# A change to a kernel

A Trainium2 kernel in raw Bass. Each change is traced through the code before it is run; then its result is given, and at the end why.

## The inputs

From the reference program:

~~~python
D_MODEL = 1024
BATCH = 1
SEQ = 1024
DEPTH = 2
DEC_BATCH = 8
DEC_SEQ = 4
PAST_LEN = 4096
PAGE_SIZE = 128
N_META = 16
N_AB = (DEPTH + 1) // 2
N_POOL = DEPTH // 2
H_A = 8
Q_LORA = 384
KV_LORA = 256
NOPE_DIM = 64
ROPE_DIM = 32
V_DIM = 64
ROPE_BASE = 10000.0
Q_BLOCK = 128
SM_SCALE = (NOPE_DIM + ROPE_DIM) ** -0.5
H_B = 8
N_B = 64
D_B = H_B * N_B
DECAY_LORA = 64
AAA_LORA = 64
GATE_LORA = 160
RWKV_IN = 3 * D_B + DECAY_LORA + AAA_LORA + GATE_LORA
MLA_IN = Q_LORA + KV_LORA + ROPE_DIM
N_IN = MLA_IN + RWKV_IN
D_MIX = H_A * V_DIM + D_B
GN_EPS = 64e-5
POOL_WINDOWS = (2, 4, 8, 16)
N_POOL_GROUPS = 4
POOL_GC = D_MODEL // N_POOL_GROUPS
W_MAX = 16
D_FF = 4 * D_MODEL
RMS_EPS = 1e-6
kernel_name = 'hybrid_mla_rwkv7_pool_step'
~~~

The reference program's inputs, by name, type and shape:

~~~text
x_prompt: float32 [1, 1024, 1024]
x_sample: float32 [8, 4, 1024]
cache_ckv: float32 [1, 320, 128, 256]
cache_kpe: float32 [1, 320, 128, 32]
page_table: int32 [8, 32]
state_wkv: float32 [1, 8, 8, 64, 64]
state_shift: float32 [1, 8, 1824]
state_pool: float32 [1, 8, 15, 1024]
meta_tokens: float32 [16, 1024]
g_mix_pre: float32 [2, 1024]
g_mix_post: float32 [2, 1024]
g_ffn_pre: float32 [2, 1024]
g_ffn_post: float32 [2, 1024]
w_in: float32 [1, 1024, 2496]
g_q: float32 [1, 384]
w_uq: float32 [1, 384, 768]
g_kv: float32 [1, 256]
w_uk: float32 [1, 256, 8, 64]
w_uv: float32 [1, 256, 8, 64]
mu_shift: float32 [1, 1824]
w0: float32 [1, 512]
w2: float32 [1, 64, 512]
a0: float32 [1, 512]
a2: float32 [1, 64, 512]
g2: float32 [1, 160, 512]
k_k: float32 [1, 512]
k_a: float32 [1, 512]
r_k: float32 [1, 8, 64]
ln_w: float32 [1, 512]
ln_b: float32 [1, 512]
w_out: float32 [1, 1024, 1024]
w_pool: float32 [1, 4, 256, 256]
pool_scale: float32 [1, 1024]
w_up: float32 [2, 1024, 4096]
w_down: float32 [2, 4096, 1024]
~~~

## The kernel

This version passes the check below. Parts that the changes do not touch are left out, as marked.

~~~python
from contextlib import ExitStack
import numpy as np
import concourse.bass as bass
from concourse import mybir
from concourse.alu_op_type import AluOpType as ALU
F32 = mybir.dt.float32
F32R = mybir.dt.float32r
ACT = mybir.ActivationFunctionType
AX = mybir.AxisListType
P = 128
D = 1024
KC = D // P
N_META, SEQ = 16, 1024
NP = N_META + SEQ
DB, DS = 8, 4
NS = DB * DS
PAD = 16
S0 = NP + PAD
TP = S0 + NS
# ... lines 20 to 23 left out
CW = 358
# ... lines 25 to 29 left out
    at, c = CTILES[n]
# ... lines 31 to 34 left out
H, HD, PAIRS = 8, 64, 4
# ... lines 36 to 43 left out
Z_Q, Z_KV, Z_PE, Z_R, Z_K, Z_V, Z_WA, Z_G, NZ = 0, 3, 5, 6, 10, 14, 18, 19, 20
N_FB = 8
SLABS = N_FB * 8
# ... lines 47 to 62 left out
NCONST, LATE = _at, CONSTS["ones"][0]
def constants():
    c = np.zeros((P, NCONST), np.float32)
    def put(name, a):
        at, n = CONSTS[name]
# ... lines 68 to 83 left out
    head = np.arange(P)[:, None] // HD
# ... lines 85 to 106 left out
        self.sem = ctx.enter_context(nc.semaphore(name))
        self.base = 0
    def at(self, n):
        return self.base + n
# ... lines 111 to 114 left out
        self.engine, self.counter, self.start, self.n = engine, counter, 0, 0
# ... lines 116 to 120 left out
        self.before, self.length = self.start + self.n, length
# ... lines 122 to 127 left out
def build(nc, io, stop_after=99):
    with ExitStack() as top:
        Program(nc, io, top).emit(stop_after)
class Program:
    def __init__(self, nc, io, top):
        self.nc, self.io, self.top = nc, io, top
        self.vec = self.sb(top, "vec", [P, NVEC])
        self.late = self.sb(top, "late_const", [P, NCONST - LATE])
        self.ps = top.enter_context(nc.psum_tensor("ps", [P, 8, 512], F32))
        self.counters, self.retired = {}, []
    def sb(self, ctx, name, shape, dt=F32, side="left"):
        return ctx.enter_context(self.nc.sbuf_tensor(name, shape, dt, side=side))
    def counter(self, name):
        if name not in self.counters:
            self.counters[name] = self.retired.pop() if self.retired else Counter(self.nc, self.top, name)
        return self.counters[name]
# ... lines 144 to 146 left out
        at = VECS[name][0] + k
        return self.vec[:, at:at + n]
    def c(self, name, rows=slice(0, P), lo=0, hi=None):
        at, n = CONSTS[name]
        of, at = (self.late, at - LATE) if at >= LATE else (self.const, at)
# ... lines 152 to 156 left out
    def project(self, z, h, last, shift, diff, w2a2):
        nc, ps, io = self.nc, self.ps, self.io
# ... lines 159 to 161 left out
        landed = [self.counter(f"slab_in{r}") for r in range(2)]
        x_in = [self.counter(f"x_in{n}") for n in range(3)]
# ... lines 164 to 170 left out
        with ExitStack() as ctx:
            raw = self.sb(ctx, "in_raw", [P, 2, KC, P])
            ring = [self.sb(ctx, f"in_split{r}", [P, 2, KC, P], F32R) for r in range(2)]
            sq = self.sb(ctx, "in_sq", [P, KC, CW])
            rstd = self.sb(ctx, "in_rstd", [P, TC])
            r4 = self.sb(ctx, "in_r4", [P, QUART])
            with nc.Block() as block:
                @block.sync
                def _(sp):
                    def slab(m):
                        if m >= 2:
                            sp.wait_ge(g["slab_tails"].sem, g["slab_tails"].at(m - 1))
                        sp.dma_start(raw[:, m % 2, :, :], io["w_in"][m:m + 1].rearrange("a p k m -> p (a k) m")).then_inc(landed[m % 2].sem, 16)
                    def x_tile(n):
                        at, c = CTILES[n]
                        sp.dma_start(x0[:, :, at:at + c], io["xc"][:, :, at:at + c]).then_inc(x_in[n].sem, 16)
# ... lines 187 to 219 left out
                        pe.wait_ge(g["slab_tails"].sem, g["slab_tails"].at(m + 1))
                        for n, (at, c) in enumerate(CTILES):
                            if m >= 2:
                                pe.wait_ge(g["emptied"].sem, g["emptied"].at(tiles_before(m - 2, n)))
# ... lines 224 to 227 left out
                            last_mm.then_inc(g["product"].sem, 1)
# ... lines 229 to 235 left out
                def _(act):
                    def head(m):
                        r = m % 2
                        act.wait_ge(landed[r].sem, landed[r].at(16 * (m // 2 + 1)))
                        if m >= 2:
                            act.wait_ge(g["product"].sem, g["product"].at(tiles_before(m - 2, 2)))
                        nc.scalar.copy(ring[r][:, 0, :, :], raw[:, r, :, :]).then_inc(g["slab_heads"].sem, 1)
# ... lines 243 to 247 left out
                    def squares(j):
                        kind, n = JOBS[j]
                        at, c = CTILES[n]
                        if j:
                            act.wait_ge(g["summed"].sem, g["summed"].at(j))
                        if kind == "pre":
                            end = nc.scalar.activation(sq[:, :, 0:c], x0[:, :, at:at + c], ACT.Square)
                        else:
                            first, chunks = FIRST[kind], CHUNKS[kind]
                            act.wait_ge(g["emptied"].sem, g["emptied"].at(tiles_before(first + chunks - 1, n)))
                            for zc, tc, w in parts(n):
                                end = nc.scalar.activation(sq[:, 0:chunks, tc:tc + w], z[:, first:first + chunks, zc:zc + w], ACT.Square)
                        end.then_inc(g["squared"].sem, 1)
# ... lines 261 to 291 left out
                        pool.wait_ge(g["slab_heads"].sem, g["slab_heads"].at(m + 1))
                        nc.gpsimd.tensor_tensor(ring[r][:, 1, :, :], raw[:, r, :, :], ring[r][:, 0, :, :].bitcast(F32), ALU.subtract).then_inc(g["slab_tails"].sem, 1)
                @block.vector
                def _(dve):
# ... lines 296 to 322 left out
                        dve.wait_ge(g["product"].sem, g["product"].at(tiles_before(m, n)))
                        for zc, tc, w in parts(n):
                            end = tt(z[:, m, zc:zc + w], ps[:, 3 * (m % 2) + n, tc:tc + w], rstd[:, at + tc:at + tc + w], ALU.mult)
                        end.then_inc(g["emptied"].sem, 1)
# ... lines 327 to 339 left out
                    for m in range(NZ):
# ... lines 341 to 354 left out
                        dve.wait_ge(g["emptied"].sem, g["emptied"].at(tiles_before(m, 2)))
                        if m == Z_PE:
                            tail = slice(32, 64)
# ... lines 358 to 369 left out
    def rwkv(self, z, last, w2a2, pair_w):
        nc, ps, io = self.nc, self.ps, self.io
# ... lines 372 to 387 left out
        def wide(i):
            return P if i < B_FULL else HD
# ... lines 390 to 397 left out
        with ExitStack() as ctx:
            def sb(name, shape):
                return self.sb(ctx, "rw_" + name, shape)
# ... lines 401 to 411 left out
            MK, MB = sb("MK", [P, 2, PAIRS, 2, CH]), sb("MB", [P, 2, PAIRS, 2, CH])
            X, BT, PM = sb("X", [P, 2, 2, PAIRS, CH]), sb("BT", [P, LEVELS, 2, PAIRS, CH]), sb("PM", [P, 2, PAIRS, CH])
            TT, eye_end = sb("TT", [P, 4, PAIRS, HD]), sb("eye_end", [P, 4, PAIRS, HD])
            S = sb("S", [P, 4, PAIRS, HD])
# ... lines 416 to 439 left out
            with nc.Block() as block:
# ... lines 441 to 452 left out
                def _(pe):
# ... lines 454 to 501 left out
                    def turn(i):
# ... lines 503 to 583 left out
                        def step_inside(js):
                            for p in range(PAIRS):
                                for n in range(2):
                                    for j in js:
                                        for e in range(2):
                                            h = 2 * p + e
                                            of, by = ((kt[row(j), h, :], vt[row(j), h, :]), (bt[row(j), h, :], wg[row(j), e, p, 0:HD]))[n]
                                            mm(ps[rr(e), 4 + j, HD * p:HD * p + HD], of, by, start=(p == 0 and n == 0), stop=False)
                        def y_inside(pairs):
                            for p in pairs:
                                for e in range(2):
                                    for n in range(2):
                                        for j in groups(i):
                                            of, by = ((MK[row(j), e, p, 1, :], vt[row(j), 2 * p + e, :]), (MB[row(j), e, p, 1, :], wg[row(j), e, p, 0:HD]))[n]
# ... lines 598 to 695 left out
                def _(act):
                    wait = waits(act)
                    copy, activation = nc.scalar.copy, nc.scalar.activation
                    def lora_in(n):
                        w, cols = wide(n), slice(n * P, n * P + wide(n))
# ... lines 701 to 704 left out
                    def gate_th(i):
                        w, cols = wide(i), slice(i * P, i * P + wide(i))
# ... lines 707 to 809 left out
                    act.wait_ge(g["halved"].sem, g["halved"].at(1))
# ... lines 811 to 826 left out
                def _(dve):
# ... lines 828 to 830 left out
                    tt, stt, ts = nc.vector.tensor_tensor, nc.vector.scalar_tensor_tensor, nc.vector.tensor_scalar
# ... lines 832 to 986 left out
                    dve.wait_ge(g["halved"].sem, g["halved"].at(1))
# ... lines 988 to 1004 left out
                def _(pool):
# ... lines 1006 to 1008 left out
                    tt, ts = nc.gpsimd.tensor_tensor, nc.gpsimd.tensor_scalar
# ... lines 1010 to 1095 left out
    def prompt_attention(self, z, w, qsn, qpe, kps):
        nc, ps, io = self.nc, self.ps, self.io
# ... lines 1098 to 1101 left out
        NB, SLOTS = len(ORDER), 3
# ... lines 1103 to 1153 left out
        with ExitStack() as ctx:
            def sb(name, shape, dt=F32):
                return self.sb(ctx, "pa_" + name, shape, dt)
# ... lines 1157 to 1167 left out
            with nc.Block() as block:
# ... lines 1169 to 1179 left out
                def _(pe):
# ... lines 1181 to 1217 left out
                    def scores(s):
# ... lines 1219 to 1229 left out
                        before = P * (b - 1)
# ... lines 1231 to 1275 left out
                def _(act):
# ... lines 1277 to 1314 left out
                    def exp(s):
# ... lines 1316 to 1318 left out
                        cols = P * b + (N_META if b < 8 else 0)
# ... lines 1320 to 1354 left out
                def _(dve):
# ... lines 1356 to 1365 left out
                    def neg_max(s):
# ... lines 1367 to 1369 left out
                        cols = P * b + (N_META if b < 8 else 0)
# ... lines 1371 to 1420 left out
    def sample_attention(self, z, qsn, qpe, kps):
        nc, ps, io = self.nc, self.ps, self.io
# ... lines 1423 to 1428 left out
        SLOTS = 8
# ... lines 1430 to 1434 left out
        with ExitStack() as ctx:
            def sb(name, shape, dt=F32):
                return self.sb(ctx, "sa_" + name, shape, dt)
            C = sb("C", [P, SLOTS, STEP, ROW])
# ... lines 1439 to 1485 left out
            with nc.Block() as block:
# ... lines 1487 to 1501 left out
                def _(pe):
                    mm = nc.tensor.matmul
                    ident = self.c("ident")
                    def turn(unit):
# ... lines 1506 to 1510 left out
                        if kind == "c":
# ... lines 1512 to 1514 left out
                            rows_in = C[:, t % SLOTS, :, :].rearrange("p j r -> p (j r)")
# ... lines 1516 to 1620 left out
                def place(copy, c, i, n, row):
                    to = qx[row:row + 32, c, n, :, :]
                    if i == 8:
                        return copy(to, qpe[:, :, :, :].rearrange("p b h t -> p b (h t)"))
                    return copy(to, qlat[32 * (i % 4):32 * (i % 4) + 32, i // 4, :, :])
# ... lines 1626 to 1661 left out
                def _(dve):
# ... lines 1663 to 1694 left out
                    tt(l[0:QR, :], l[0:QR, :], ln[:, :], ALU.add).then_inc(g["l_done"].sem, 1)
# ... lines 1696 to 1700 left out
                    tt(parts, turned, mT[:, :].unsqueeze(1).to_broadcast(over), ALU.subtract).then_inc(g["spread"].sem, 1)
                    dve.wait_ge(g["w_exp"].sem, g["w_exp"].at(1))
                    link(tt(wl[:, :], dT[:, :], ps[0:DB, 0, P:2 * P], ALU.mult))
                    link(nc.vector.tensor_reduce(rT[:, :], wl[:, :].rearrange("b (c q) -> b q c", c=4), AX.X, ALU.add))
# ... lines 1705 to 1713 left out
                g[n].passed(events)
            for n in ("ml_turn", "spread", "w_exp", "w_norm", "w_turn", "w_sel", "olat_prod", "olat_done", "sa_o", "sa_out"):
                g[n].passed(1)
            for arrived, pages in zip(pages_in, LANES):
                for one in arrived:
# ... lines 1719 to 1730 stand in the diff
        OUT_SLOTS = 3 * KC
        FIRST = {p: SLABS * n for n, p in enumerate(PASSES)}
        N_SLABS = SLABS * len(PASSES)
        KEPT = WMAX - 1
        def place(i):
            layer, group = PASSES[i // SLABS]
            return layer, group, i % SLABS // SL, i % SL
        products, uses = [], {}
        last_on_bank = {}
        for i in range(N_SLABS):
            layer, group, fb, r = place(i)
            uses[i] = []
            for half in range(1 if r < UP else 2):
                for at, n in enumerate(GROUPS[group]):
# ... lines 1745 to 1748 left out
        number = {key: q for q, key in enumerate(products)}
        ups = [(i, n) for i, half, n in products if i % SL < UP]
        up_number = {key: e for e, key in enumerate(ups)}
        def done_slab(i):
            return 1 + max(q for q, *_ in uses[i])
# ... lines 1754 to 1756 left out
        MIX0 = {t: KC * (t + 1) for t in range(3)}
# ... lines 1758 to 1772 left out
        def cols(t):
            at, c = CTILES[t]
            return slice(at, at + c)
        def wide(t):
            return CTILES[t][1]
        own = [NP - CTILES[t][0] if t == 2 else wide(t) for t in range(3)]
        CHUNK = 4 * TP
        with ExitStack() as ctx:
            def sb(name, shape, dt=F32, scope=ctx):
                return self.sb(scope, "ds_" + name, shape, dt)
            def shared(name, size, *uses):
                made = []
                for use in uses:
                    with ExitStack() as one:
                        made.append(use(lambda *a: sb(*a, scope=one)))
                sb(name, [P, size // 4])
                return made
            def h_tile(t):
                return lambda new: new(f"h{t}", [P, 2, KC, wide(t)], F32R)
            def pool_tiles(t):
                def use(new):
                    L = KEPT + own[t]
                    made = [new(f"ext{t}", [P, KC, L]), new(f"wa{t}", [P, 2, L]), new(f"wb{t}", [P, 2, L])]
                    if t == 2:
                        made.append(new("full", [P, KC, DB, KEPT + DS]))
                    return made
                return use
            def squares(n):
                def use(new):
# ... lines 1802 to 1846 stand in the diff
                            sp.dma_start(full[:, :, :, 0:KEPT], io["pool_rows"]).then_inc(g["rows_in"].sem, 16)
                        if i == FIRST[1, 0] + 23:
                            sp.wait_ge(g["h_one"].sem, g["h_one"].at(3 * KC))
                            sp.dma_start(io["pool_p"], ext[2][:, :, own[2]:own[2] + KEPT]).then_inc(g["pool_out"].sem, 16)
                            sp.dma_start(io["pool_s"], full[:, :, :, DS:KEPT + DS]).then_inc(g["pool_out"].sem, 16)
                    for t in range(2):
                        sp.wait_ge(g["x_new"].sem, g["x_new"].at(KC * POST_NUMBER[LAST(t)] + KC))
                        sp.dma_start(io["y"][:, :, cols(t)], x[:, :, cols(t)]).then_inc(g["stored"].sem, 16)
                    for pair in range(KC // 2):
                        sp.wait_ge(g["x_new"].sem, g["x_new"].at(KC * POST_NUMBER[LAST(2)] + pair + 1))
                        sp.wait_ge(g["x_late"].sem, g["x_late"].at(pair + 1))
                        sp.dma_start(io["y"][:, 2 * pair:2 * pair + 2, cols(2)], x[:, 2 * pair:2 * pair + 2, cols(2)]).then_inc(g["stored"].sem, 16)
                    sp.wait_ge(g["pool_out"].sem, g["pool_out"].at(32))
                    sp.wait_ge(g["stored"].sem, g["stored"].at(96))
                @block.tensor
                def _(pe):
                    mm = nc.tensor.matmul
                    def sums(j, part):
                        if by_pool(j):
                            pe.wait_ge(g["added"].sem, g["added"].at(added_at(j, 3)))
                            for q, at, c in quarters(wide(tile_of(j))):
                                end = mm(ps[32 * q:32 * q + 32, 6, 0:c], self.c("ones", hi=32), sq[0][:, 0, at:at + c], start=True, stop=True)
# ... lines 1869 to 1884 left out
                        pe.wait_ge(g["pooled"].sem, g["pooled"].at(4 * t + grp + 1))
                        if t or grp:
                            pe.wait_ge(g["pool_y"].sem, g["pool_y"].at(4 * t + grp))
# ... lines 1888 to 1890 left out
                        end.then_inc(g["pool_prod"].sem, 1)
                    def chains(slot):
# ... lines 1893 to 1904 left out
                        for t, start in BETWEEN.items():
# ... lines 1906 to 1914 left out
                            elif o in (13, 15, 17, 19):
                                if o == 13 and t == 0:
                                    pe.wait_ge(g["pool_in"].sem, g["pool_in"].at(16))
# ... lines 1918 to 1926 left out
                        for t, start in ENDING.items():
                            ending(t, slot - start)
                    def ending(t, o):
                        if o in (0, 1):
                            sums(LAST(t), 2 * o)
                            sums(LAST(t), 2 * o + 1)
                        elif o == 2:
# ... lines 1934 to 1952 stand in the diff
                                pe.wait_ge(g["emptied"].sem, g["emptied"].at(before + 1))
                            if r < UP:
                                if fb == 0 and r == 0:
                                    pe.wait_ge(g["h_tail"].sem, g["h_tail"].at(KC * (PREPARED[layer, n] + 1)))
                                for k in range(KC):
                                    end = self.three_passes(ps[:, bank, 0:c], split[i % 2], k, slice(0, P), h[n], k, 0, c, k == 0, k == KC - 1)
                                end.then_inc(g["product"].sem, 1)
# ... lines 1960 to 1962 left out
                            for k in range(UP - 1 if r == UP else UP):
                                end = self.three_passes(ps[:, bank, 0:c], split[i % 2], UP * half + k, slice(0, P), u, k, u_cols(n).start, c, k == 0, k == UP - 1)
                            if r > UP:
                                end.then_inc(g["product"].sem, 1)
                        if r == UP:
                            for q, half, n, bank, before in uses[i]:
                                if half == 0:
                                    pe.wait_ge(g["u_tail"].sem, g["u_tail"].at(up_number[i - 1, n] + 1))
                                self.three_passes(ps[:, bank, 0:wide(n)], split[i % 2], UP * half + UP - 1, slice(0, P), u, UP - 1, u_cols(n).start, wide(n),
                                                  False, True).then_inc(g["product"].sem, 1)
                        if i >= N_SLABS - 3:
                            sums(LAST(2), i - N_SLABS + 3)
                        chains(OUT_SLOTS + i)
                    sums(LAST(2), 3)
# ... lines 1977 to 1987 stand in the diff
                            if by_pool(j):
                                act.wait_ge(g["added"].sem, g["added"].at(added_at(j, part - 1)))
                            else:
                                act.wait_ge(g["summed"].sem, g["summed"].at(events[j] + part - 1))
                        if by_pool(j) and part:
                            nc.scalar.activation(sq[1][:, :, 0:wide(t)], src[:, 2 * part:2 * part + 2, cols(t)], ACT.Square).then_inc(g["squared"].sem, 1)
                            return
                        nc.scalar.activation(sq[part % 2][:, :, 0:wide(t)], src[:, 2 * part:2 * part + 2, cols(t)], ACT.Square).then_inc(g["squared"].sem, 1)
# ... lines 1996 to 2002 left out
                    def heads(layer, t, j, ks):
                        for k in ks:
                            x_ready(j, k)
                            nc.scalar.activation(h[t][:, 0, k, :], x[:, k, cols(t)], ACT.Copy, scale=self.v("g_ffn_pre", KC * layer + k)).then_inc(g["h_head"].sem, 1)
                    def pool_evacuate(t, grp):
                        act.wait_ge(g["pool_prod"].sem, g["pool_prod"].at(4 * t + grp + 1))
                        for half in range(2):
                            end = nc.scalar.activation(y[:, 2 * grp + half, cols(t)], ps[:, 4 + half, 0:wide(t)], ACT.Copy, scale=self.v("pool_scale", 2 * grp + half))
                        end.then_inc(g["pool_y"].sem, 1)
                    def chains(slot):
                        for t, start in MIX0.items():
                            o = slot - start
                            if o in (0, 1):
                                if o == 0:
                                    act.wait_ge(g["out_done"].sem, g["out_done"].at(KC * (t + 1)))
# ... lines 2018 to 2027 left out
                        for t, start in BETWEEN.items():
                            o = slot - start
                            if o in (0, 1):
                                if o == 0:
                                    act.wait_ge(g["emptied"].sem, g["emptied"].at(done_slab(FIRST[0, t // 2] + SLABS - 1)))
# ... lines 2033 to 2043 left out
                            elif o in (15, 17, 19, 21):
                                act.wait_ge(g["pool_y"].sem, g["pool_y"].at(4 * t + (o - 15) // 2 + 1))
# ... lines 2046 to 2048 left out
                            elif 25 <= o < 29:
                                if o == 25 and t == 2:
                                    act.wait_ge(g["pool_out"].sem, g["pool_out"].at(32))
# ... lines 2052 to 2055 left out
                        for t, start in ENDING.items():
                            ending(t, slot - start)
                    def ending(t, o):
                        if o in (0, 1):
                            if o == 0:
                                act.wait_ge(g["emptied"].sem, g["emptied"].at(done_slab(FIRST[1, t // 2] + SLABS - 1)))
                            square(LAST(t), 2 * o, y)
# ... lines 2063 to 2079 stand in the diff
                                e = up_number[i, n]
                                act.wait_ge(g["emptied"].sem, g["emptied"].at(number[i, 0, n] + 1))
                                nc.scalar.activation(rl[:, e % 2, 0:wide(n)], rl[:, e % 2, 0:wide(n)], ACT.Square).then_inc(g["u_squared"].sem, 1)
                                act.wait_ge(g["u_squared"].sem, g["u_squared"].at(e + 1))
                                nc.scalar.copy(u[:, 0, r, u_cols(n)], rl[:, e % 2, 0:wide(n)]).then_inc(g["u_head"].sem, 1)
                    for part in range(4):
                        act.wait_ge(g["emptied"].sem, g["emptied"].at(done_slab(N_SLABS - 4 + part)))
                        square(LAST(2), part, y)
                    root(LAST(2))
# ... lines 2089 to 2094 stand in the diff
                            pool.wait_ge(g["squared"].sem, g["squared"].at(4 * j + part + 1))
                            if part:
                                pool.wait_ge(g["added"].sem, g["added"].at(added_at(j, part - 1)))
                                add(sq[1][:, 0, 0:c], sq[1][:, 0, 0:c], sq[1][:, 1, 0:c], ALU.add).then_inc(g["added"].sem, 1)
                                pool.wait_ge(g["added"].sem, g["added"].at(added_at(j, part) - 1))
                            with_part = sq[1][:, 0, 0:c] if part else sq[0][:, 1, 0:c]
                            add(sq[0][:, 0, 0:c], sq[0][:, 0, 0:c], with_part, ALU.add).then_inc(g["added"].sem, 1)
                    n = POST_NUMBER[LAST(2)]
                    for k in range(1, KC, 2):
                        pool.wait_ge(g["scaled"].sem, g["scaled"].at(KC * n + k + 1))
                        add(x[:, k, cols(2)], x[:, k, cols(2)], y[:, k, cols(2)], ALU.add).then_inc(g["x_late"].sem, 1)
                @block.vector
                def _(dve):
# ... lines 2108 to 2116 stand in the diff
                    def post(j, gain, first, ks):
                        t, n = tile_of(j), POST_NUMBER[j]
                        dve.wait_ge(g["spread"].sem, g["spread"].at(j + 1))
                        for k in ks:
                            end = stt(out=y[:, k, cols(t)], in0=y[:, k, cols(t)], scalar=self.v(gain, first + k), in1=ps[:, 7, 0:wide(t)], op0=ALU.mult, op1=ALU.mult)
# ... lines 2122 to 2125 left out
                        for k in ks:
# ... lines 2127 to 2129 left out
                            tt(x[:, k, cols(t)], x[:, k, cols(t)], y[:, k, cols(t)], ALU.add).then_inc(g["x_new"].sem, 1)
                    def keep_rate(j):
                        t = tile_of(j)
                        dve.wait_ge(g["spread"].sem, g["spread"].at(j + 1))
                        copy(rstd[:, cols(t)], ps[:, 7, 0:wide(t)]).then_inc(g["applied"].sem, 1)
                        dve.wait_ge(g["applied"].sem, g["applied"].at(j + 1))
                    def tails(layer, t, ks):
                        for k in ks:
                            dve.wait_ge(g["h_head"].sem, g["h_head"].at(KC * PREPARED[layer, t] + k + 1))
                            stt(out=h[t][:, 1, k, :], in0=x[:, k, cols(t)], scalar=self.v("g_ffn_pre", KC * layer + k), in1=h[t][:, 0, k, :].bitcast(F32),
                                op0=ALU.mult, op1=ALU.subtract).then_inc(g["h_tail"].sem, 1)
                    def h_one(t, ks):
# ... lines 2142 to 2148 left out
                        if t == 2 and 0 in ks:
                            dve.wait_ge(g["rows_in"].sem, g["rows_in"].at(16))
# ... lines 2151 to 2157 left out
                            end.then_inc(g["h_one"].sem, 1)
                        if KC - 1 in ks:
                            dve.wait_ge(g["h_one"].sem, g["h_one"].at(KC * (t + 1)))
# ... lines 2161 to 2163 left out
                    def window_sums(t, grp):
                        ks, L = slice(2 * grp, 2 * grp + 2), KEPT + own[t]
                        dve.wait_ge(g["h_one"].sem, g["h_one"].at(KC * t + 2 * grp + 2))
                        if t or grp:
                            dve.wait_ge(g["pooled"].sem, g["pooled"].at(4 * t + grp))
                        src, to, other = ext[t][:, ks, :], wa[t], wb[t]
                        ssrc, sto, sother = full[:, ks], sa[:, :, :, :], sbb[:, :, :, :]
                        for step in range(grp + 1):
# ... lines 2172 to 2174 left out
                            if t == 2:
                                for k in range(2):
                                    end = tt(sto[:, k, :, lo:], ssrc[:, k, :, lo:], ssrc[:, k, :, lo - shift:KEPT + DS - shift], ALU.add)
# ... lines 2178 to 2181 left out
                    def pool(t, grp, src, ssrc):
                        w, ks, at = WINDOWS[grp], slice(2 * grp, 2 * grp + 2), CTILES[t][0]
                        skip = 16 if t == 0 else 0
                        if skip:
                            ramp = self.c("ramp", lo=16 * grp, hi=16 * grp + 16).unsqueeze(1).to_broadcast([P, 2, 16])
                            link(tt(y[:, ks, 0:16], src[:, :, KEPT:KEPT + 16], ramp, ALU.mult))
                            link(tt(y[:, ks, 0:16], y[:, ks, 0:16], ext[t][:, ks, KEPT:KEPT + 16], ALU.subtract))
                        if t == 2:
                            for k in range(2):
                                stt(out=y[:, 2 * grp + k, NP:TC].rearrange("p (b t) -> p b t", b=DB), in0=ssrc[:, k, :, KEPT:],
                                    scalar=1.0 / w, in1=full[:, 2 * grp + k, :, KEPT:], op0=ALU.mult, op1=ALU.subtract)
                        stt(out=y[:, ks, at + skip:at + own[t]], in0=src[:, :, KEPT + skip:], scalar=1.0 / w, in1=ext[t][:, ks, KEPT + skip:],
                            op0=ALU.mult, op1=ALU.subtract).then_inc(g["pooled"].sem, 1)
                    windows = {}
                    def chains(slot):
                        for t, start in MIX0.items():
                            o = slot - start
# ... lines 2199 to 2207 stand in the diff
                                invert(FFN0(t))
                            elif o == 7:
                                keep_rate(FFN0(t))
                        for t, start in BETWEEN.items():
                            o = slot - start
# ... lines 2213 to 2226 left out
                            if 11 <= o < 15:
                                h_one(t, range(2 * (o - 11), 2 * (o - 11) + 2))
# ... lines 2229 to 2233 left out
                                tails(1, t, range(2 * (o - 25), 2 * (o - 25) + 2))
                        for t, start in ENDING.items():
                            ending(t, slot - start)
                    def ending(t, o):
                        if o == 2:
# ... lines 2239 to 2251 stand in the diff
                            dve.wait_ge(g["product"].sem, g["product"].at(q + 1))
                            if r < UP:
                                e = up_number[i, n]
                                if e >= 2:
                                    dve.wait_ge(g["u_tail"].sem, g["u_tail"].at(e - 1))
                                stt(out=rl[:, e % 2, 0:c], in0=ps[:, bank, 0:c], scalar=0.0, in1=rstd[:, cols(n)], op0=ALU.max, op1=ALU.mult).then_inc(g["emptied"].sem, 1)
                                continue
                            m = 2 * (r - UP) + half
                            if fb == 0:
                                copy(y[:, m, cols(n)], ps[:, bank, 0:c]).then_inc(g["emptied"].sem, 1)
                            else:
                                tt(y[:, m, cols(n)], y[:, m, cols(n)], ps[:, bank, 0:c], ALU.add).then_inc(g["emptied"].sem, 1)
                        if r < UP:
                            for n in GROUPS[group]:
                                e = up_number[i, n]
                                dve.wait_ge(g["u_head"].sem, g["u_head"].at(e + 1))
                                tt(u[:, 1, r, u_cols(n)], rl[:, e % 2, 0:wide(n)], u[:, 0, r, u_cols(n)].bitcast(F32), ALU.subtract).then_inc(g["u_tail"].sem, 1)
                        elif r == SL - 1:
                            dve.wait_ge(g["emptied"].sem, g["emptied"].at(done_slab(i)))
                    for o in range(2, 7):
                        ending(2, o)
                    dve.wait_ge(g["x_new"].sem, g["x_new"].at(KC * len(POSTS) - KC // 2))
                    chain.close()
    def emit(self, stop_after):
# ... lines 2276 to 2281 stand in the diff
            last = self.sb(mix, "last", [P, 15, 1 + DB])
            w2a2 = self.sb(mix, "w2a2", [P, D_B])
            with ExitStack() as inner:
                h = self.sb(inner, "h0", [P, 2, KC, TC], F32R, side="right")
                shift = self.sb(inner, "shift_rows", [P, 15, DB], side="right")
                diff = self.sb(inner, "diff", [P, 1, TP], side="right")
# ... lines 2288 to 2305 left out
def lay_out(i):
    f = {k: np.asarray(a) for k, a in i.items()}
    out = {}
    def cols(a):
        return a.reshape(-1, P).T
# ... lines 2311 to 2327 left out
    for layer in range(2):
        for fb in range(N_FB):
# ... lines 2330 to 2335 left out
        at, n = VECS[name]
# ... lines 2337 to 2341 left out
    tail = np.zeros(P, np.float32)
# ... lines 2343 to 2351 left out
    for name, of in (("lnw", "ln_w"), ("lnb", "ln_b")):
# ... lines 2353 to 2375 left out
def kernel(**inputs):
# ... lines 2377 to 2380 left out
    io = {k: nc.dram_tensor(k + "_dram", a.shape, mybir.dt.from_np(a.dtype), kind="ExternalInput").ap() for k, a in arrays.items()}
    for k, shape in OUTS.items():
        io[k] = nc.dram_tensor(k + "_dram", shape, F32, kind="ExternalOutput").ap()
# ... lines 2384 to 2402 left out
~~~

## The check

Each version is built for the chip and then run in the instruction-level simulator with its race detector on. The run must end, and the outputs must be finite and agree with the reference within bounds. A version can fail by a data race, a semaphore race, a deadlock, NaN or inf, wrong values, a read of memory that it has not written, or a refusal by the build. The simulator fills memory that was never written with NaN and refuses most reads of bytes that still belong to an earlier tile.

## Change 1, to the kernel above

~~~diff
--- before.py
+++ after.py
@@ -1719,12 +1719,13 @@
                     one.passed(16 * len(pages) * STEPS // SLOTS)
     def dense(self, z):
         nc, ps, io = self.nc, self.ps, self.io
-        names = ("x_in", "pool_in", "rows_in", "pool_out", "stored", "out_prod", "out_done", "slab_heads", "slab_tails", "product", "emptied",
+        names = ("pool_in", "rows_in", "pool_out", "stored", "out_prod", "out_done", "slab_heads", "slab_tails", "product", "emptied",
                  "u_squared", "u_head", "u_tail", "h_head", "h_tail", "squared", "summed", "root", "inverse", "spread", "applied", "scaled", "x_new",
-                 "added", "x_late", "h_one", "pooled", "pool_prod", "pool_y")
+                 "added", "x_late", "h_one", "pooled", "pool_prod", "pool_y",
+                 "z_head", "z_tail", "z_tail_pool")
         g = {n: self.counter(n) for n in names}
         landed = [self.counter(f"slab_in{r}") for r in range(2)]
-        wout_in = [self.counter(f"wout_in{m}") for m in range(KC)]
+        x_in = [self.counter(f"x_in{t}_of_dense") for t in range(3)]
         GROUPS = ((0, 1), (2,))
         PASSES = [(layer, group) for layer in range(2) for group in range(2)]
         UP, SL = 4, 8
@@ -1802,45 +1803,47 @@
                     new(f"under_sq{n}", [P, 16 * CW])
                     return new(f"sq{n}", [P, 2, CW])
                 return use
-            def w_out(names, room=None):
-                return lambda new: [new(f"wout{m}", [P, KC, P]) for m in names]
+            def z_first(new):
+                return new("zh0", [P, KC, wide(0)], F32R), new("zl0", [P, KC, wide(0)], F32R)
+            def z_part(name, ts):
+                return lambda new: [new(f"{name}{t}", [P, KC, wide(t)], F32R) for t in ts]
             def middle(new):
                 return new("u", [P, 2, UP, 2 * CW], F32R), new("w_pool", [P, 4, 2, 2 * P]), new("rl", [P, 2, CW])
             h, pools, sq = [None] * 3, [None] * 3, [None] * 2
             h[0], pools[0], sq[0] = shared("zone0", 6 * CHUNK, h_tile(0), pool_tiles(0), squares(0))
-            (u, wp, rl), = shared("zone1", 8 * CHUNK, middle)
-            h[1], pools[1], sq[1] = shared("zone2", 6 * CHUNK, h_tile(1), pool_tiles(1), squares(1))
+            (u, wp, rl), later_tails = shared("zone1", 8 * CHUNK, middle, z_part("zl", (1, 2)))
+            h[1], pools[1], sq[1], (zh0, zl0) = shared("zone2", 6 * CHUNK, h_tile(1), pool_tiles(1), squares(1), z_first)
             x, y = sb("x", [P, KC, TC]), sb("y", [P, KC, TC])
-            h[2], pools[2], first_slabs = shared("zone3", 4 * 16 * CW, h_tile(2), pool_tiles(2), w_out(range(5)))
-            raws, (seventh,) = shared("zone4", 4 * 2 * KC * P, lambda new: [new(f"raw{r}", [P, KC, P]) for r in range(2)],
-                                      lambda new: [new("under_wout", [P, KC, P]), new("wout7", [P, KC, P])][1:])
-            (ring0,), = shared("zone5", 4 * 2 * KC * P, lambda new: [new("split0", [P, 2, KC, P], F32R)])
-            (ring1,), more_slabs = shared("zone6", 4 * 2 * KC * P, lambda new: [new("split1", [P, 2, KC, P], F32R)], w_out((5, 6)))
-            split = [ring0, ring1]
-            wout = first_slabs + more_slabs + [seventh]
+            h[2], pools[2], later_heads = shared("zone3", 4 * 16 * CW, h_tile(2), pool_tiles(2), z_part("zh", (1, 2)))
+            raws, = shared("zone4", 4 * 2 * KC * P, lambda new: [new(f"raw{r}", [P, KC, P]) for r in range(2)])
+            split = [sb(f"split{r}", [P, 2, KC, P], F32R) for r in range(2)]
+            zh, zl = [zh0] + later_heads, [zl0] + later_tails
             rstd, r4, carry = sb("rstd", [P, TC]), sb("r4", [P, QUART]), sb("carry", [P, KC, KEPT])
             sa, sbb = (sb(n, [P, 2, DB, KEPT + DS]) for n in ("sa", "sb"))
             ext, wa, wb = ([one[n] for one in pools] for n in range(3))
             full = pools[2][3]
+            def z_rows(k, t):
+                return z[:, (Z_K + k if k < PAIRS else Z_R + k - PAIRS), cols(t)]
             def u_cols(n):
                 return slice(0, wide(n)) if n != 1 else slice(CW, CW + wide(1))
             with nc.Block() as block:
                 @block.sync
                 def _(sp):
-                    def slab(i):
-                        layer, group, fb, r = place(i)
-                        if i >= 2:
-                            sp.wait_ge(g["slab_tails"].sem, g["slab_tails"].at(i - 1))
-                        of = io["w_mlp"][layer * SLABS + fb * SL + r:layer * SLABS + fb * SL + r + 1]
-                        sp.dma_start(raws[i % 2][:, :, :], of.rearrange("a p k m -> p (a k) m")).then_inc(landed[i % 2].sem, 16)
-                    for m in range(KC):
-                        sp.dma_start(wout[m][:, :, :], io["w_out"][m:m + 1].rearrange("a p k m -> p (a k) m")).then_inc(wout_in[m].sem, 16)
-                    sp.dma_start(x[:, :, :], io["xc"]).then_inc(g["x_in"].sem, 16)
-                    slab(0)
-                    sp.wait_ge(g["out_prod"].sem, g["out_prod"].at(OUT_SLOTS))
-                    for i in range(1, N_SLABS):
-                        slab(i)
+                    def slab(n):
+                        if n >= 2:
+                            sp.wait_ge(g["slab_tails"].sem, g["slab_tails"].at(n - 1))
+                        if n < OUT_SLOTS:
+                            of = io["w_out"][n % KC:n % KC + 1]
+                        else:
+                            layer, group, fb, r = place(n - OUT_SLOTS)
+                            of = io["w_mlp"][layer * SLABS + fb * SL + r:layer * SLABS + fb * SL + r + 1]
+                        sp.dma_start(raws[n % 2][:, :, :], of.rearrange("a p k m -> p (a k) m")).then_inc(landed[n % 2].sem, 16)
+                    for n in range(OUT_SLOTS):
+                        slab(n)
+                    for i in range(N_SLABS):
+                        slab(OUT_SLOTS + i)
                         if i == 2:
+                            sp.wait_ge(g["out_prod"].sem, g["out_prod"].at(OUT_SLOTS))
                             sp.dma_start(wp[:, :, :, :], io["w_pool"]).then_inc(g["pool_in"].sem, 16)
                         if i == FIRST[1, 0] + 1:
                             sp.wait_ge(g["product"].sem, g["product"].at(done_slab(FIRST[1, 0] - 1)))
@@ -1934,19 +1937,23 @@
                             spread(LAST(t))
                     for slot in range(OUT_SLOTS):
                         t, m = divmod(slot, KC)
-                        if t == 0:
-                            pe.wait_ge(wout_in[m].sem, wout_in[m].at(16))
+                        pe.wait_ge(g["slab_tails"].sem, g["slab_tails"].at(slot + 1))
                         if slot >= 2:
                             pe.wait_ge(g["out_done"].sem, g["out_done"].at(slot - 1))
                         for k in range(KC):
-                            end = mm(ps[:, slot % 2, 0:wide(t)], wout[m][:, k, :], z[:, (Z_K + k if k < PAIRS else Z_R + k - PAIRS), cols(t)], start=(k == 0), stop=(k == KC - 1))
+                            if m == 0:
+                                done, before = (g["z_tail"], 0) if t == 0 else (g["z_tail_pool"], KC * (t - 1))
+                                pe.wait_ge(done.sem, done.at(before + k + 1))
+                            head, rest = zh[t][:, k, :], zl[t][:, k, :]
+                            for n, (a, by) in enumerate(((0, head), (0, rest), (1, head))):
+                                end = mm(ps[:, slot % 2, 0:wide(t)], split[slot % 2][:, a, k, :], by, start=(k == 0 and n == 0), stop=(k == KC - 1 and n == 2))
                         end.then_inc(g["out_prod"].sem, 1)
                         chains(slot)
                     pe.wait_ge(g["out_done"].sem, g["out_done"].at(OUT_SLOTS))
                     for i in range(N_SLABS):
                         layer, group, fb, r = place(i)
                         ready = PREPARED[layer, 0]
-                        pe.wait_ge(g["slab_tails"].sem, g["slab_tails"].at(i + 1))
+                        pe.wait_ge(g["slab_tails"].sem, g["slab_tails"].at(OUT_SLOTS + i + 1))
                         for q, half, n, bank, before in uses[i]:
                             c = wide(n)
                             if before is not None:
@@ -1977,11 +1984,15 @@
                     spread(LAST(2))
                 @block.scalar
                 def _(act):
-                    def head(i):
-                        act.wait_ge(landed[i % 2].sem, landed[i % 2].at(16 * (i // 2 + 1)))
-                        if i >= 2:
-                            act.wait_ge(g["product"].sem, g["product"].at(done_slab(i - 2)))
-                        nc.scalar.copy(split[i % 2][:, 0, :, :], raws[i % 2][:, :, :]).then_inc(g["slab_heads"].sem, 1)
+                    def head(n):
+                        act.wait_ge(landed[n % 2].sem, landed[n % 2].at(16 * (n // 2 + 1)))
+                        if n >= OUT_SLOTS + 2:
+                            act.wait_ge(g["product"].sem, g["product"].at(done_slab(n - OUT_SLOTS - 2)))
+                        elif n >= 2:
+                            act.wait_ge(g["out_prod"].sem, g["out_prod"].at(n - 1))
+                        nc.scalar.copy(split[n % 2][:, 0, :, :], raws[n % 2][:, :, :]).then_inc(g["slab_heads"].sem, 1)
+                    def z_head(t, k):
+                        nc.scalar.copy(zh[t][:, k, :], z_rows(k, t)).then_inc(g["z_head"].sem, 1)
                     def square(j, part, src):
                         t = tile_of(j)
                         if part >= 2:
@@ -2063,17 +2074,22 @@
                             square(LAST(t), 2 * o + 1, y)
                         elif o == 2:
                             root(LAST(t))
+                    head(0)
+                    for k in range(KC):
+                        z_head(0, k)
+                    head(1)
                     for slot in range(OUT_SLOTS):
                         t, m = divmod(slot, KC)
-                        if slot == 12:
-                            head(0)
                         chains(slot)
+                        if t < 2:
+                            z_head(t + 1, m)
                         act.wait_ge(g["out_prod"].sem, g["out_prod"].at(slot + 1))
                         nc.scalar.copy(y[:, m, cols(t)], ps[:, slot % 2, 0:wide(t)]).then_inc(g["out_done"].sem, 1)
+                        head(slot + 2)
                     for i in range(N_SLABS):
                         layer, group, fb, r = place(i)
-                        if i + 1 < N_SLABS:
-                            head(i + 1)
+                        if 1 < i + 1 < N_SLABS:
+                            head(OUT_SLOTS + i + 1)
                         chains(OUT_SLOTS + i)
                         if r < UP:
                             for n in GROUPS[group]:
@@ -2089,6 +2105,13 @@
                 @block.gpsimd
                 def _(pool):
                     add = nc.gpsimd.tensor_tensor
+                    for n in range(OUT_SLOTS):
+                        t, k = divmod(n, KC)
+                        pool.wait_ge(g["slab_tails"].sem, g["slab_tails"].at(n + 1))
+                        pool.dma_start(x[:, k, cols(t)], io["xc"][:, k, cols(t)]).then_inc(x_in[t].sem, 16)
+                        if t < 2:
+                            pool.wait_ge(g["z_head"].sem, g["z_head"].at(KC + n + 1))
+                            add(zl[t + 1][:, k, :], z_rows(k, t + 1), zh[t + 1][:, k, :].bitcast(F32), ALU.subtract).then_inc(g["z_tail_pool"].sem, 1)
                     for j in range(6, 18):
                         c = wide(tile_of(j))
                         for part in range(4):
@@ -2108,9 +2131,9 @@
                     chain = Chain(dve, self.counter("dve_own"))
                     link = chain.link
                     tt, stt, copy = nc.vector.tensor_tensor, nc.vector.scalar_tensor_tensor, nc.vector.tensor_copy
-                    def tail(i):
-                        dve.wait_ge(g["slab_heads"].sem, g["slab_heads"].at(i + 1))
-                        tt(split[i % 2][:, 1, :, :], raws[i % 2][:, :, :], split[i % 2][:, 0, :, :].bitcast(F32), ALU.subtract).then_inc(g["slab_tails"].sem, 1)
+                    def tail(n):
+                        dve.wait_ge(g["slab_heads"].sem, g["slab_heads"].at(n + 1))
+                        tt(split[n % 2][:, 1, :, :], raws[n % 2][:, :, :], split[n % 2][:, 0, :, :].bitcast(F32), ALU.subtract).then_inc(g["slab_tails"].sem, 1)
                     def invert(j):
                         dve.wait_ge(g["root"].sem, g["root"].at(j + 1))
                         nc.vector.reciprocal(r4[:, :], r4[:, :]).then_inc(g["inverse"].sem, 1)
@@ -2199,9 +2222,13 @@
                             if o == 2:
                                 invert(POST0(t))
                             elif o in (3, 4):
-                                if t == 0 and o == 3:
-                                    dve.wait_ge(g["x_in"].sem, g["x_in"].at(16))
+                                if o == 3:
+                                    dve.wait_ge(x_in[t].sem, x_in[t].at(16 * KC))
                                 post(POST0(t), "g_mix_post", 0, range(4 * (o - 3), 4 * (o - 3) + 4))
+                        if slot < OUT_SLOTS:
+                            tail(slot + 2)
+                        for t, start in MIX0.items():
+                            o = slot - start
                             if o in (4, 5):
                                 tails(0, t, range(4 * (o - 4), 4 * (o - 4) + 4))
                             elif o == 6:
@@ -2239,13 +2266,17 @@
                             invert(LAST(t))
                         elif 3 <= o < 7:
                             post(LAST(t), "g_ffn_post", KC, range(2 * (o - 3), 2 * (o - 3) + 2))
+                    tail(0)
+                    for k in range(KC):
+                        dve.wait_ge(g["z_head"].sem, g["z_head"].at(k + 1))
+                        tt(zl[0][:, k, :], z_rows(k, 0), zh[0][:, k, :].bitcast(F32), ALU.subtract).then_inc(g["z_tail"].sem, 1)
+                    tail(1)
                     for slot in range(OUT_SLOTS):
                         chains(slot)
-                    tail(0)
                     for i in range(N_SLABS):
                         layer, group, fb, r = place(i)
-                        if i + 1 < N_SLABS:
-                            tail(i + 1)
+                        if 1 < i + 1 < N_SLABS:
+                            tail(OUT_SLOTS + i + 1)
                         chains(OUT_SLOTS + i)
                         for q, half, n, bank, before in uses[i]:
                             c = wide(n)
@@ -2276,6 +2307,8 @@
         for lane in range(2):
             for r in range(8):
                 self.counter(f"pages_in{lane}_{r}")
+        for t in range(3):
+            self.counter(f"x_in{t}_of_dense")
         with ExitStack() as mix:
             z = self.sb(mix, "z", [P, NZ, TP])
             self.const = self.sb(mix, "const", [P, LATE])
~~~

### Trace

1. Hunks in order.
 - Names: drops `x_in` and `wout_in`, adds `z_head`, `z_tail`, `z_tail_pool` and three `x_in{t}_of_dense`.
 - Zones: `zh0`/`zl0` go under zone2, `zl1`/`zl2` under zone1, `zh1`/`zh2` under zone3. `wout` goes; `raws` and `split` become plain.
 - SP: w_out slabs 0..23 are streamed through `raws`, MLP slabs become 24+i, and the `wp` load waits on `out_prod`.
 - PE: three F32R products per k into bank `slot % 2`.
 - ACT: `head(n)` renumbered, `z_head` added.
 - Pool: x loads by DMA, plus the z tails of tiles 1 and 2.
 - DVE: `tail(n)`, `x_in[t]`, tails placed inside `chains`, z tail of tile 0.
 - emit: the three x counters are made early.

2. Do the new tiles fit? TP = 1040+16+32 = 1088, so CHUNK = 4352 bytes. Tile widths do not exceed CW = 358.
 - `zh0`+`zl0` = 2·8·358·4 = 22912 at most, against zone2's 26112.
 - `zl1`+`zl2` is at most 22912, against zone1's 34816.
 - `zh1`+`zh2` is at most 22912, and zone3 is 4·16·358 = 22912.
 Each tile is 32·width bytes, so 32-byte padding adds nothing. The `split` pair and `raws` keep 8192 bytes each, as the old zones had. The total does not grow.

3. Does `sq[1]`, written early, overlap `zh0`/`zl0`? `squares` first takes `new(f"under_sq{n}", [P, 16 * CW])`, so sq1 begins at byte 22912 of zone2, at or beyond the end of `zl0`. No overlap.

4. Does the unpacking match? `raws, = shared(...)` gets a one-element list. `(u, wp, rl), later_tails` gets two results. zone2 has four uses and four targets, the last a pair. `zh = [zh0] + later_heads` has three entries. `w_out`'s users are all replaced in the printed lines.

5. Slab pipeline, first trips. SP issues slabs 0 and 1 freely. Slab 2 waits `slab_tails` 1, and `tail(0)` itself waited for `head(0)`, so both readers of raw0 are done. ACT runs `head(0)`, eight `z_head(0,k)`, `head(1)`. DVE runs `tail(0)`, eight z tails each waiting `z_head` k+1, then `tail(1)`. PE slot 0 waits `slab_tails` 1 and then `z_tail` 1..8. Nothing in that prefix needs PE, so slot 0 starts.

6. Middle trip, slot 9. PE needs `slab_tails` 10 (`tail(9)`, DVE slot 7) and `out_done` 8 (ACT slot 7). At the end of its slot 9, ACT runs `head(11)`, which waits `out_prod` 10: slot 9 was the last reader of split1, so the overwrite is ordered. DVE `tail(11)` follows `slab_heads` 12.

7. Last trips. ACT slots 22 and 23 make heads 24 and 25 after `out_prod` 23 and 24; DVE makes tails 24 and 25. In the MLP loop `1 < i + 1` skips i = 0 and starts with slab 26 at i = 1. `head(26)` takes the first branch, `done_slab(0)`, which is slab 24's use of split0. PE slab i waits `slab_tails` 24+i+1. With 24 even, n%2 equals i%2, and `landed` at 16·(n//2+1) continues from 12 slabs per lane. i = 254 makes slab 279, the last one, so every index appears once.

8. Can the added DVE-to-PE dependence close a cycle inside `chains`? In slot s DVE waits for ACT's `head(s+2)`, at the end of ACT's slot s, which needs PE's slot-s matmuls; those need `tail(s)` from DVE slot s-2.
 Slot 10 (t=0, o=2): `invert` comes before `tail(12)` and needs ACT's root, and PE still has `tail(10)` and `tail(11)` ahead.
 Slots 11 and 12: `post`, which raises `x_new`, stands before the tail, so ACT chains waiting for `x_new` are released before DVE waits for ACT's head.
 Slot 12's `tails(0, t, ...)`, waiting for `h_head`, stands after the tail. Slot 14's `invert(FFN0)` stands after `tail(16)`, which needs PE's slot-14 matmuls and ACT's slot 14, not PE's slot-14 chains.
 The exact ACT and PE offsets for FFN0 are left out. In the printed ending pattern, squares and sums precede root, root precedes invert, and invert precedes spread. With that shape no cycle appears.

9. Pool progress. For n = 7 it waits `slab_tails` 8 (DVE slot 5) and `z_head` 16 (ACT slot 7, issued before ACT waits for slot 7's product). PE slot 8 needs `z_tail_pool` 1..8, available then. For n = 15 the waits are `slab_tails` 16 (slot 13) and `z_head` 24 (slot 15); PE slot 16 needs 9..16. n = 23 needs `slab_tails` 24 from DVE slot 21, and x tile 2 is first wanted at slot 27. No wait on Pool leads back to itself.

10. Are the x loads counted safely? Eight DMAs per tile share `x_in[t]`, and the only wait is the full 16·8 = 128. The Trainium skill's DMA page says intermediate values do not tell which bytes landed; only the total is used. `post` with o = 4 follows on the same engine, and other printed users come after `x_new` or `scaled`. Each tile has its own counter, and the name differs from project's `x_in{n}`.

11. Are reused bytes ordered?
 - h[1] over `zh0`/`zl0`: ACT writes it after tile 1's post, while PE read the z tiles in slots 0..7, behind `out_prod` waits already made by ACT.
 - h[2] over `zh1`/`zh2`: written after `x_new` of tile 2, which follows `out_done` 24; Pool's reads precede `z_tail_pool`, on which PE waited.
 - `wp` over zone1: `sp.wait_ge(g["out_prod"].sem, g["out_prod"].at(OUT_SLOTS))`.
 - `rl` and `u`: written after the first MLP products and `emptied`. PE matmuls complete in program order, by the skill's TensorE page, so the z reads have ended.

12. Operands and numerics. `z_rows` uses the old row mapping, 10..13 then 6..9, and the same `cols(t)`. Both matmul operands are now F32R, of a width h[n] already uses; the output stays within one bank. `start` is set only at k=0,n=0 and `stop` at k=7,n=2. The omitted tail-by-tail product is tiny. The Pool subtract touches SBUF only and has the operand form of project's. DVE inputs both start at partition 0.

13. Semaphores. `z_head` is raised by ACT only, `z_tail` by DVE only, `z_tail_pool` by Pool only, each awaited at an exact in-order count. How counters are retired is left out; the change takes fewer in dense (nine dropped, three added) and creates three early.

14. Weighing. No fault was found. The riskiest new dependence is DVE's `tail(slot + 2)` inside `chains`; it is closed by its place after `post` and by `head(slot + 2)` needing `out_prod` slot+1. The riskiest new storage is `zh1`/`zh2`, filling zone3 to the byte at most, closed by the 22912 sum. Remaining doubt lies in left-out chain offsets and counter handling. The forecast is a pass.

Verdict before the run: it passes the check (chance of passing: 86 in 100).

### Result

The version failed with a data race.

~~~text
RaceCondition: Single-core race (core 0)
WRITE(ds_zl1) without proper synchronization with prior op READ(z) which is DVE instruction #1252, but this WRITE is only synchronized with DVE instructions through #1247.
Prior Instruction I-34103 : DVE TensorTensor wait:S[halved]>=6 out=[dt.float32r@ds_zl0_set+1432:[[2864, 128], [1, 358]]] in=[dt.float32@z_set+6528:[[21760, 128], [1, 358]], dt.float32@ds_zh0_set+1432:[[2864, 128], [1, 358]]] op=AluOpType.subtract  update:S[z_tail]++1
Current Instruction I-33801 :  PL TensorTensor wait:S[halved]>=10 out=[dt.float32r@ds_zl1_set:[[2864, 128], [1, 358]]] in=[dt.float32@z_set+11238:[[21760, 128], [1, 358]], dt.float32@ds_zh1_set:[[2864, 128], [1, 358]]] op=AluOpType.subtract  update:S[z_tail_pool]++1
~~~

## Trying a fix

Pool's first write of `ds_zl1` is not ordered after DVE instruction #1252, which reads `z` for `zl0`, k=4. Pool n=0 waits only for `slab_tails` 1 and `z_head` 9. Offset 6528 is 6·1088, the start of `z` row 6. The zones, 6+8+6 times `CHUNK` = 4·TP, match the 20 rows of `z`, so zone1 likely lies on rows 6..13, the very rows `z_rows` reads. `z_part("zl", (1, 2))` set this off; more waits could not save rows that later z heads still need. Each tail must land on bytes whose last reader is done, and the dense zones leave no other tile free. In place this holds: Pool, after `z_head`, is the last reader. Zone row `(k + PAIRS) % KC` matches `z_rows`. `zh0`/`zl0` lie on unread rows; zone3 lies past `z`.

~~~diff
--- before.py
+++ after.py
@@ -1812,5 +1812,5 @@
             h, pools, sq = [None] * 3, [None] * 3, [None] * 2
             h[0], pools[0], sq[0] = shared("zone0", 6 * CHUNK, h_tile(0), pool_tiles(0), squares(0))
-            (u, wp, rl), later_tails = shared("zone1", 8 * CHUNK, middle, z_part("zl", (1, 2)))
+            (u, wp, rl), (over_z,) = shared("zone1", 8 * CHUNK, middle, lambda new: [new("over_z", [P, KC, TP], F32R)])
             h[1], pools[1], sq[1], (zh0, zl0) = shared("zone2", 6 * CHUNK, h_tile(1), pool_tiles(1), squares(1), z_first)
             x, y = sb("x", [P, KC, TC]), sb("y", [P, KC, TC])
@@ -1818,5 +1818,7 @@
             raws, = shared("zone4", 4 * 2 * KC * P, lambda new: [new(f"raw{r}", [P, KC, P]) for r in range(2)])
             split = [sb(f"split{r}", [P, 2, KC, P], F32R) for r in range(2)]
-            zh, zl = [zh0] + later_heads, [zl0] + later_tails
+            zh, zl = [zh0] + later_heads, [zl0]
+            def z_rest(k, t):
+                return zl[0][:, k, :] if t == 0 else over_z[:, (k + PAIRS) % KC, cols(t)]
             rstd, r4, carry = sb("rstd", [P, TC]), sb("r4", [P, QUART]), sb("carry", [P, KC, KEPT])
             sa, sbb = (sb(n, [P, 2, DB, KEPT + DS]) for n in ("sa", "sb"))
@@ -1945,5 +1947,5 @@
                                 done, before = (g["z_tail"], 0) if t == 0 else (g["z_tail_pool"], KC * (t - 1))
                                 pe.wait_ge(done.sem, done.at(before + k + 1))
-                            head, rest = zh[t][:, k, :], zl[t][:, k, :]
+                            head, rest = zh[t][:, k, :], z_rest(k, t)
                             for n, (a, by) in enumerate(((0, head), (0, rest), (1, head))):
                                 end = mm(ps[:, slot % 2, 0:wide(t)], split[slot % 2][:, a, k, :], by, start=(k == 0 and n == 0), stop=(k == KC - 1 and n == 2))
@@ -2112,5 +2114,5 @@
                         if t < 2:
                             pool.wait_ge(g["z_head"].sem, g["z_head"].at(KC + n + 1))
-                            add(zl[t + 1][:, k, :], z_rows(k, t + 1), zh[t + 1][:, k, :].bitcast(F32), ALU.subtract).then_inc(g["z_tail_pool"].sem, 1)
+                            add(z_rest(k, t + 1), z_rows(k, t + 1), zh[t + 1][:, k, :].bitcast(F32), ALU.subtract).then_inc(g["z_tail_pool"].sem, 1)
                     for j in range(6, 18):
                         c = wide(tile_of(j))
~~~

Each Pool subtract writes only the bytes it reads, after the one other reader, `z_head`, has finished; tile 0's columns are disjoint. PE's waits on `z_tail_pool` and the `wp` load's wait on `out_prod` still order later uses. `over_z` takes 8·1088·4 = 34816 bytes, exactly zone1. The main risk is that zone0 does not begin exactly where `z` began, which rests on a left-out allocation order; the sizes and the message support it. A hidden second fault is also possible. Chance of passing: 82 in 100.

The patched version passed the check.

The run confirms that, in place, the Pool tails pass the same check; the patched version was not run on a chip. It cures the fault and gives up none of the change's overlap: no wait is added. The pass supports, but does not isolate, the guess at left-out allocation that zone1 lies exactly on rows 6..13. "The dense zones leave no other tile free" was not counted out and is unproven.

## Why change 1 failed

A tensor laid over one still being read may be written only where the last read is done, by another engine or by a later trip of the same loop. Order alone would not help here. With zone1 starting at row 6 of `z`, as the sizes and the message indicate, Pool's trip n=1 overwrites row 6, elements 358 to 715, which its own trip n=4 reads as `z_rows(4, 1)`. Program order itself destroys an operand, so a chip run would be harmed (not run).

Before the change zone1 held only `middle`, whose `wp` load stood behind PE's last output product.

The trace in hindsight. Step 11 went wrong. It listed `h[1]`, `h[2]`, `wp`, `rl` and `u` as the users of reused bytes and asked only when the new tiles are overwritten, never what they overwrite themselves. Step 2 used `8 * CHUNK` purely as a space bound, and step 12 checked the rows of `z_rows` without their addresses, so `z` was in effect taken for separate storage.

Step 9 tested Pool for progress only. Step 14 therefore ranked `zh1`/`zh2` as the riskiest new storage, when it was `zl1`/`zl2`. It also left what lies beneath the zones out of its remaining doubt, and forecast a pass.

To carry over. When a change writes a scratch zone earlier than before, compare the zone sizes with the tensors still being read and find which rows lie beneath it. Then check, trip by trip, that no write lands on bytes that are still to be read, by another engine or by a later trip of the same loop. Other columns of the same row may still be unread, as in the patched version.
